# A change to a kernel

A Trainium2 kernel in Tile. Each change is traced through the code before it is run; then its result is given, and at the end why.

## The inputs

From the reference program:

~~~python
D_MODEL = 1024
BATCH = 1
SEQ = 512
DEPTH = 2
HEAD_DIM = 64
ROPE_DIM = HEAD_DIM // 4
ROPE_THETA = 500000.0
NORM_EPS = 1e-6
NEG_INF = -1e30
FORCE_SCORE = 1e6
MOBA_HEADS = D_MODEL // (2 * HEAD_DIM)
MOBA_BLOCK = 256
MOBA_TOPK = 3
MOBA_QCHUNK = 32
DIFF_HEADS = D_MODEL // (4 * HEAD_DIM)
DIFF_VDIM = 2 * HEAD_DIM
DIFF_QCHUNK = 128
MOBA_W = MOBA_HEADS * HEAD_DIM
DIFF_QK_W = DIFF_HEADS * 2 * HEAD_DIM
DIFF_V_W = DIFF_HEADS * DIFF_VDIM
EVEN_IN = 3 * MOBA_W + 2 * DIFF_QK_W + DIFF_V_W
EVEN_MIX = MOBA_W + DIFF_V_W
NSA_HEADS = D_MODEL // HEAD_DIM
NSA_GROUP = 4
NSA_KV_HEADS = NSA_HEADS // NSA_GROUP
CMP_BLOCK = 32
CMP_STRIDE = 16
CMP_HIDDEN = 256
SLC_BLOCK = 64
SLC_TOPN = 16
WINDOW = 512
NSA_QCHUNK = 16
NSA_Q_W = NSA_HEADS * HEAD_DIM
NSA_KV_W = NSA_KV_HEADS * HEAD_DIM
ODD_IN = NSA_Q_W + 6 * NSA_KV_W + 3 * NSA_HEADS
ODD_MIX = NSA_Q_W
MOE_GROUPS = 4
MOE_PER_GROUP = 4
MOE_EXPERTS = MOE_GROUPS * MOE_PER_GROUP
MOE_TOPK = 2
MOE_FF = 256
def setup_inputs(seed: int = 0) -> dict:
    key = jax.random.key(seed)
    ks = jax.random.split(key, 28)
    D = D_MODEL
    def nrm(k, shape, std):
        return jax.random.normal(k, shape, jnp.float32) * std
    return {
        'x': nrm(ks[0], (BATCH, SEQ, D), 1.0),
        'c': nrm(ks[1], (BATCH, D), 1.0),
        'norm1_g': 1.0 + nrm(ks[2], (DEPTH, D), 0.02),
        'norm2_g': 1.0 + nrm(ks[3], (DEPTH, D), 0.02),
        'final_g': 1.0 + nrm(ks[4], (D,), 0.02),
        'ada_w': nrm(ks[5], (DEPTH, D, 6 * D), 0.5 * D ** -0.5),
        'ada_b': nrm(ks[6], (DEPTH, 6 * D), 0.02),
        'ev_w_in': nrm(ks[7], (N_EVEN, D, EVEN_IN), D ** -0.5),
        'ev_w_out': nrm(ks[8], (N_EVEN, EVEN_MIX, D), EVEN_MIX ** -0.5),
        'ev_lambda': nrm(ks[9], (N_EVEN, 4, HEAD_DIM), 0.1),
        'ev_subln_g': 1.0 + nrm(ks[10], (N_EVEN, DIFF_VDIM), 0.02),
        'od_w_in': nrm(ks[11], (N_ODD, D, ODD_IN), D ** -0.5),
        'od_w_out': nrm(ks[12], (N_ODD, ODD_MIX, D), ODD_MIX ** -0.5),
        'od_cmp_pos': nrm(ks[13], (N_ODD, 2, CMP_BLOCK, HEAD_DIM), 0.1),
        'od_cmp_w1': nrm(ks[14], (N_ODD, 2, CMP_BLOCK * HEAD_DIM, CMP_HIDDEN), (CMP_BLOCK * HEAD_DIM) ** -0.5),
        'od_cmp_b1': nrm(ks[15], (N_ODD, 2, CMP_HIDDEN), 0.01),
        'od_cmp_w2': nrm(ks[16], (N_ODD, 2, CMP_HIDDEN, HEAD_DIM), CMP_HIDDEN ** -0.5),
        'od_cmp_b2': nrm(ks[17], (N_ODD, 2, HEAD_DIM), 0.01),
        'moe_wg': nrm(ks[18], (DEPTH, D, MOE_GROUPS), D ** -0.5),
        'moe_bg': nrm(ks[19], (DEPTH, MOE_GROUPS), 0.01),
        'moe_we': nrm(ks[20], (DEPTH, D, MOE_EXPERTS), D ** -0.5),
        'moe_be': nrm(ks[21], (DEPTH, MOE_EXPERTS), 0.01),
        'moe_w_gate': nrm(ks[22], (DEPTH, MOE_EXPERTS, D, MOE_FF), D ** -0.5),
        'moe_w_up': nrm(ks[23], (DEPTH, MOE_EXPERTS, D, MOE_FF), D ** -0.5),
        'moe_w_down': nrm(ks[24], (DEPTH, MOE_EXPERTS, MOE_FF, D), MOE_FF ** -0.5),
    }
def setup_inputs(seed=0):
    import zlib
    import numpy as np
    out = dict(_drawn_inputs(seed))
    spreads = {}
    factors = {'norm1_g': 8.0,
     'norm2_g': 3.867,
     'final_g': 8.384,
     'ev_lambda': 8.0,
     'ev_subln_g': 8.0,
     'od_cmp_pos': 5.939,
     'od_cmp_b1': 8.0,
     'od_cmp_b2': 26.249,
     'moe_bg': 7.323,
     'moe_be': 8.0}
    for name, (base, spread) in spreads.items():
        noise = np.random.default_rng([zlib.crc32(name.encode()), seed]).standard_normal(out[name].shape)
        drawn = base * np.exp(spread * noise) if base else spread * noise
        out[name] = jnp.asarray(drawn.astype(out[name].dtype))
    for name, factor in factors.items():
        out[name] = (out[name] * factor).astype(out[name].dtype)
    return out
~~~

## The kernel

This version passes the check below. Parts that the changes do not touch are left out, as marked.

~~~python
import math
from contextlib import ExitStack, contextmanager
import concourse.bass as bass
import concourse.tile as tile
from concourse import mybir
from concourse.masks import make_identity
from concourse._compat import with_exitstack
F32 = mybir.dt.float32
F32R = mybir.dt.float32r
BF = mybir.dt.bfloat16
I32 = mybir.dt.int32
AF = mybir.ActivationFunctionType
ALU = mybir.AluOpType
AX = mybir.AxisListType
D = 1024
S = 512
NT = 4
KC = 8
EPS = 1e-6
NEXP = 16
FF = 256
CAP = 96
SLOT_TILES = NEXP * CAP // 128
# ... lines 24 to 29 stand in the diff
WB = 5
QO = (0, 1)
BGP = 0
SCP = 0
LAMBDA_INIT = 0.8 - 0.6 * math.exp(-0.3 * 0)
@with_exitstack
def hybrid_kernel(ctx: ExitStack, tc: tile.TileContext, A: dict, out: bass.AP, dbg=None):
    nc = tc.nc
    PSUM = bass.MemoryType.PSUM
    def mkpool(name, side="left"):
        return tc.tile_pool(name=name, bufs=1, side=side, reuse_waits="tile")
    cst = ctx.enter_context(mkpool("cst"))
    wp = ctx.enter_context(mkpool("wp"))
    dr = ctx.enter_context(tc.tile_pool(name="dr", bufs=1, space=bass.MemoryType.DRAM))
    pp = ctx.enter_context(tc.tile_pool(name="pp", bufs=1, space=PSUM))
    def ps(tag, dt=F32):
        return pp.tile([128, 512], dt, name="ps" + tag, tag=tag, bufs={"S": 3, "P": 2, "T": 2, "O": 1}[tag])
# ... lines 47 to 51 left out
    def dump(name, ap):
        if dbg is not None and name in dbg:
            nc.sync.dma_start(dbg[name], ap)
    X = cst.tile([128, NT, D], F32, name="X")
    x = [X[:, i, :] for i in range(NT)]
    wr = cst.tile([128, KC, 20], F32, name="wr")
    br = cst.tile([128, 20], F32, name="br")
    g1 = cst.tile([128, D], F32, name="g1")
    idw = wp.tile([128, 4, 256], F32, name="w", tag="w", bufs=WB)[:, 0, :128]
# ... lines 61 to 64 left out
    identb = cst.tile([128, 128], BF, name="identb")
    nc.gpsimd.tensor_copy(identb, ident)
    onesb = cst.tile([128, 1], BF, name="onesb")
# ... lines 68 to 70 left out
    def load_const(name, shape, dt=F32):
        o = cst.tile(shape, dt, name="c_" + name)
        def load(pool):
# ... lines 74 to 76 left out
            tc.keep_in_program_order(nc.scalar.dma_start(t, A[name]))
            if dt != F32:
                nc.vector.tensor_copy(o, t)
        late.append(load)
# ... lines 81 to 83 left out
    cmask = load_const("k_cmask", [128, 128], BF)
    zmask = load_const("k_zmask", [128, NT])
    tri = load_const("k_tri", [128, 128], BF)
    iotas = load_const("k_iota", [128, CAP], BF)
    cmpmT = load_const("k_cmpmaskT", [128, S], BF)
# ... lines 89 to 97 left out
    def evac(o, i, n, which=None):
        ca, cd = n / 1.2 + 60, n / 0.96 + 65
        if which == "a" or (which is None and load["a"] + ca <= load["d"] + cd):
# ... lines 101 to 104 left out
            nc.vector.tensor_copy(o, i)
    ct = cst.tile([128, KC], F32, name="ct")
    nc.sync.dma_start(ct, A["c"].rearrange("a (p k) -> p (a k)", k=KC))
    ce = cst.tile([128, KC], F32, name="ce")
    nc.scalar.activation(ce, ct, AF.Exp, scale=-1.0)
    nc.vector.tensor_scalar(ce, ce, 1.0, None, op0=ALU.add)
    nc.vector.reciprocal(ce, ce)
    cs = cst.tile([128, KC, 32], F32, name="cs")
    nc.gpsimd.memset(cs, 0.0)
# ... lines 114 to 119 stand in the diff
        if rows == "p":
            v = src.rearrange("(p k) c -> p k c", k=KC)
        else:
            v = src.rearrange("(k p) c -> p k c", p=128)
        nc.sync.dma_start(t[:, :, o:o + n], v[:, 4 * q:4 * q + 4, c0:c0 + n])
        return t
    def ada_half(l, part, c, pool, keep=None):
        p = ps("S")
        ts = []
        for q in range(2):
            ts.append(raw_piece(A["ada_w"][l], q, part * D + c * 256, 256))
        for q in QO:
            for k in range(4):
                nc.tensor.matmul(p[32 * k:32 * k + 32, :256], cs[:, 4 * q + k, :], ts[q][:, k, :],
                                 start=(q == QO[0]), stop=(q == QO[1]), tile_position=(0, 32 * k))
        if keep is not None:
# ... lines 136 to 140 left out
    def mod_col(l, part, name, rows="(p k) -> p k"):
        t4 = wp.tile([128, 4, KC], F32, name="mc4", tag="mc4", bufs=1)
        for j in range(4):
            nc.sync.dma_start(t4[:, j, :], modp[l][part][j].rearrange(rows, k=KC))
        b = wp.tile([128, KC], F32, name="mcb", tag="mcb", bufs=2)
        nc.sync.dma_start(b, A["ada_b"][l, part * D:(part + 1) * D].rearrange(rows, k=KC))
        o = cst.tile([128, KC], F32, name=name)
# ... lines 148 to 150 left out
    def mod_affine(l, sh, sc, g_ap, nm, rows="(p k) -> p k"):
        g = wp.tile([128, KC], F32, name="mcg", tag="mcg", bufs=1)
        nc.sync.dma_start(g, g_ap.rearrange(rows, k=KC))
        s = mod_col(l, sc, f"s{nm}", rows)
        nc.vector.scalar_tensor_tensor(s, s, 1.0, g, op0=ALU.add, op1=ALU.mult)
        return s, mod_col(l, sh, f"b{nm}", rows)
    def mod_store(l, part, i):
        o = mod_col(l, part, f"g{l}_{part}")
        nc.sync.dma_start(modg[l][i].rearrange("a (p k) -> p (a k)", k=KC), o)
    def rstd_of(ms, n, count, eps=None, out=None):
        r = wp.tile([128, 4], F32, name="rstd", tag="rstd", bufs=3)
        nh = wp.tile([128, 4], F32, name="nh", tag="nh", bufs=3)
        nc.gpsimd.memset(nh, -0.5)
        if eps is None:
# ... lines 165 to 167 left out
        if out is None:
# ... lines 169 to 171 left out
    def normed(xs, ns):
        for i in range(NT):
            ms = wp.tile([128, 1], F32, name="ms", tag="ms", bufs=4)
            nc.scalar.activation(ns[i], xs[i], AF.Square, accum_out=ms)
            r = rstd_of(ms, 1, D)
            if i % 2:
                nc.gpsimd.tensor_scalar(ns[i], xs[i], r[:, 0:1], 1.0, op0=ALU.mult, op1=ALU.mult)
            else:
                nc.vector.tensor_scalar(ns[i], xs[i], r[:, 0:1], None, op0=ALU.mult)
    def split(hi, lo, src, n, pool_lo=False):
        nc.scalar.copy(hi, src)
        e = nc.gpsimd if pool_lo else nc.vector
        e.tensor_tensor(lo, src, hi.bitcast(F32), op=ALU.subtract)
        cost(n / 1.2 + 93, 0 if pool_lo else n / 0.96 + 65)
    def feat(ns, s, b, hi, lo, pool, ks=range(KC), rows="p"):
        for k in ks:
            t = ps("T")
            for i in range(NT):
                nc.tensor.transpose(t[:, i * 128:(i + 1) * 128],
                                    ns[i][:, k::KC] if rows == "p" else ns[i][:, k * 128:(k + 1) * 128], ident)
            f = pool.tile([128, S], F32, name="ftmp", tag="raw", bufs=2)
            nc.vector.tensor_scalar(f, t, s[:, k:k + 1], b[:, k:k + 1], op0=ALU.mult, op1=ALU.add)
            split(hi[:, k, :], lo[:, k, :], f, S, pool_lo=(k % 2 == 1))
    def product(xh, xl, cols, consume, pool, rows="p", scale=None, qs=(0, 1), pk=4, banks=("P", "S"), by_rows=False):
        n = sum(c[2] for c in cols)
        per = 2 if n <= 256 and not by_rows else 1
        held = []
        pk, sk = (pk, 2) if n <= 256 else (2, 1)
        banks = [ps(banks[0]) for _ in range(2)] + [ps(banks[1]) for _ in range(NT // per - 2)]
        def row(i, k):
# ... lines 202 to 204 left out
            for v, (xx, ww) in enumerate(((xh, wh), (xl, wh), (xh, wl))):
# ... lines 206 to 208 left out
        for q in qs:
            for h in range(4 // pk):
                w = wp.tile([128, 1024], F32, name="w", tag="w", bufs=WB)[:, :pk * n]
                w = w.rearrange("p (k c) -> p k c", c=n)
                o = 0
                for src, c0, m in cols:
                    v = src.rearrange("(p k) c -> p k c", k=KC) if rows == "p" else \
                        src.rearrange("(k p) c -> p k c", p=128)
# ... lines 217 to 219 left out
                for k4 in range(pk):
                    if k4 % sk == 0:
                        w2 = w[:, k4:k4 + sk]
                        if scale is not None:
                            nc.vector.tensor_tensor(w2, w2, scale[:, None, :].to_broadcast([128, sk, n]), op=ALU.mult)
# ... lines 225 to 229 left out
                    held.append((wh[:, k4 % sk], wl[:, k4 % sk]))
# ... lines 231 to 242 left out
    class Background:
# ... lines 244 to 246 left out
        def add(self, gen):
            self.q.append(gen)
# ... lines 249 to 262 left out
    def run(gen):
        for _ in gen:
            pass
    class Attn:
        def __init__(self, pool, top, rows):
            self.pool, self.top, self.rows = pool, top, rows
            self.hi = pool.tile([128, KC, S], F32R, name="hTh", tag="hTh", bufs=1)
            self.lo = top.tile([128, KC, S], F32R, name="hTl", tag="hTl", bufs=1)
        def proj(self, cols, consume, **how):
            return product(self.hi, self.lo, cols, consume, self.top, rows=self.rows, **how)
# ... lines 273 to 285 left out
        def q_tile(self):
            return self.pool.tile([128, 4, S], F32R, name="qT", tag="qT", bufs=2)
        def k_tile(self):
            return self.pool.tile([128, 4, 2, S], F32R, name="kT", tag="kT", bufs=2)
        def q_chunk(self, w, c0, qT, **how):
            pool = self.pool
            def use(i, p):
                raw = self.top.tile([128, 4, 64], F32, name="raw", tag="raw", bufs=2)
                nc.scalar.activation(raw, p.rearrange("p (h d) -> p h d", h=4), AF.Copy, scale=0.125)
                cost(300)
                self.rope(raw, i, 4)
                st = pool.tile([128, 4, 128], F32R, name="qst", tag="st", bufs=2)
                split(st[:, :, 0:64], st[:, :, 64:128], raw, 256)
                t = ps("T", F32R)
                for h in range(4):
                    nc.tensor.transpose(t[:, h * 128:(h + 1) * 128], st[:, h, :], identr)
                evac(qT[:, :, i * 128:(i + 1) * 128], t.bitcast(F32).rearrange("p (h t) -> p h t", h=4), 512)
            return self.proj([(w, c0, 256)], use, **how)
        def k_chunk(self, w, c0, kT):
            pool = self.pool
            def use(i, p):
# ... lines 307 to 309 left out
                st = pool.tile([128, 4, 192], F32R, name="kst", tag="st", bufs=2)
# ... lines 311 to 320 left out
        def scores(self, qh, kh):
            pool = self.pool
            sm = pool.tile([128, NT], F32, name="sm", tag="sm", bufs=6)
            P = []
# ... lines 325 to 328 left out
                    bank = ps("S")
# ... lines 330 to 364 left out
        t = [pool.tile([128, 2, S], F32, name="oT", tag="nrm", bufs=4) for _ in range(4)]
        return [t[k // 2][:, k % 2, :] for k in range(8)]
    def even_attn(l, bp, ns, ada, mlp):
        with mkpool(f"at{l}") as pool, mkpool(f"top{l}") as top:
            at = Attn(pool, top, "k")
            w = A["ev_w_in"][0]
            groups = [(1536, 2048, 2560), (1792, 2304, 2816), (0, 512, 1024), (256, 768, 1280)]
# ... lines 372 to 377 left out
            ct_ = ps("O")
# ... lines 379 to 390 left out
                p = ps("O")
# ... lines 392 to 421 left out
            oT = alloc_o(bp)
# ... lines 423 to 442 left out
            def moba_pair(hh, qT, kT, v):
                heads = []
                for h in (hh % 4, hh % 4 + 1):
                    P, sm = at.scores(qT[:, h], kT[:, h])
# ... lines 447 to 453 left out
                    o = ps("O")
# ... lines 455 to 475 left out
                o = ps("O")
# ... lines 477 to 503 left out
            for gi in range(4):
                na = N_ADA[gi + 1] if gi < 3 else len(ada)
                if gi < 3:
                    nxt, gens = group_proj(gi + 1)
# ... lines 508 to 531 left out
    def odd_attn(l, bp, ns, ada, mlp):
        s1, b1 = mod_affine(l, 0, 1, A["norm1_g"][l], f"a{l}")
        with mkpool(f"at{l}") as pool, mkpool(f"top{l}") as top:
# ... lines 535 to 548 left out
            def use_c(a):
                def use(i, p):
# ... lines 551 to 559 left out
            def compress(a):
                posr = small([16, 2, 64], "posr")
                nc.sync.dma_start(posr, A["od_cmp_pos"][0, a].rearrange("(h l) d -> l h d", h=2))
                pt = ps("O")
# ... lines 564 to 574 left out
                hid = ps("S")
# ... lines 576 to 588 left out
                nc.sync.dma_start(b1c, A["od_cmp_b1"][0, a].rearrange("(p o) -> p o", o=2))
# ... lines 590 to 598 left out
                nc.scalar.activation(ht, ht, AF.Tanh, scale=math.sqrt(2.0 / math.pi))
                nc.vector.scalar_tensor_tensor(ht, ht, 1.0, hx, op0=ALU.add, op1=ALU.mult)
                nc.vector.tensor_scalar(ht, ht, 0.5, None, op0=ALU.mult)
                if a == 0:
                    w2 = small([128, 2, 2, 64], "w2")
                    b2 = small([128, 1], "b2k")
                    for v in range(2):
                        nc.sync.dma_start(w2[:, :, v, :], A["od_cmp_w2"][0, a].rearrange("(p o) d -> p o d", o=2))
                        nc.sync.dma_start(b2[64 * v:64 * v + 64], A["od_cmp_b2"][0, a].rearrange("(d a) -> d a", a=1))
                    kc = ps("O")
# ... lines 609 to 615 left out
                else:
                    w2 = small([128, 2, 2, 64], "w2")
                    nc.sync.dma_start(w2[:, :, 0, :], A["od_cmp_w2"][0, a].rearrange("(p o) d -> p o d", o=2))
                    b2 = small([128, 64], "b2v")
                    nc.sync.dma_start(b2, A["od_cmp_b2"][0, a:a + 1].to_broadcast([128, 64]))
# ... lines 621 to 623 left out
                    for g in range(4):
                        vc = ps("O")
# ... lines 626 to 634 left out
            oT = alloc_o(bp)
            ksT, kwT = at.k_tile(), at.k_tile()
            def use_vw(i, p):
                evac(vw[:, i, :], p[:, :256], 256)
                nc.scalar.activation(gt[:, i, :], p[:, 256:304], AF.Exp, scale=-1.0)
# ... lines 640 to 646 left out
            def cmp_probs(g, qT):
                st = ps("S")
                nc.tensor.matmul(st, identb, cmpmT, start=True, stop=False, skip_group_check=True)
                for v in range(2):
                    for h in range(4):
                        nc.tensor.matmul(st[32 * h:32 * h + 32, :], cmpK[:, v, g * 32:g * 32 + 32].bitcast(F32),
                                         qT[:, h, :].bitcast(F32), start=False, stop=(v == 1),
                                         skip_group_check=True, tile_position=(0, 32 * h))
                ss = top.tile([128, S], F32, name="ss", tag="raw", bufs=2)
                evac(ss, st, 512)
# ... lines 657 to 675 left out
                pcT = pool.tile([128, S], F32, name="pcT", tag="pcT", bufs=2)
# ... lines 677 to 679 left out
            def finish_last(*next_pair):
                if pend:
                    g, h0, b, heads, v, pcT = pend.pop()
                    if b == 0:
                        acc[0] = ps("O")
# ... lines 685 to 688 left out
                    if b == 1:
                        for h in (h0, h0 + 1):
                            r0 = 64 * (h % 2)
                            n0 = slice(32 * h, 32 * h + 32)
                            nc.tensor.matmul(o[r0:r0 + 64, :], cmpV[n0, g, :], pcT[n0, :], start=False, stop=True,
                                             tile_position=(32 * h, r0))
                        evac(oT[(g * 4 + h0) // 2], o, 512)
                if next_pair:
                    pend.append(next_pair)
            acc = [None]
            def group(g, qT, per):
                pcT = cmp_probs(g, qT)
                for h0 in (0, 2):
                    for b, (kT, v) in enumerate(((ksT, vs), (kwT, vw))):
                        heads = []
                        for h in (h0, h0 + 1):
                            P, sm = at.scores(qT[:, h], kT[:, g])
                            bg.step(per)
                            nc.vector.reciprocal(sm, sm)
                            nc.vector.tensor_tensor(sm, sm, g3[:, :, g * 4 + h, 1 + b], op=ALU.mult)
                            at.normalise(P, sm)
                            heads.append(P)
# ... lines 711 to 713 left out
            for g in range(4):
                if g < 3:
                    nq = at.q_tile()
                    na = -(-len(ada) // (3 - g))
                    extra = [ada_units([ada.pop(0)], top) for _ in range(na)]
# ... lines 719 to 721 left out
                else:
                    mlp.prepare()
                    bg.add(out_half(l, A["od_w_out"][0], 0, oT, pool, "hTh", top))
# ... lines 725 to 731 left out
            for k in range(8):
                dump(f"oT{l}_{k}", oT[k])
            run(out_half(l, A["od_w_out"][0], 1, oT, top, "hTl", top, mlp))
    def out_half(l, w, half, oT, pool, tag, top, rt=None):
        o2 = pool.tile([128, 2, 4, S], F32R, name="o2", tag=tag, bufs=1)
        for k in range(4):
            split(o2[:, 0, k], o2[:, 1, k], oT[4 * half + k], S, pool_lo=(k % 2 == 1))
            yield
        for c in range(4):
            cc = slice(c * 256, (c + 1) * 256)
            def use(i, p):
# ... lines 743 to 746 left out
            last = rt is not None and c == 3
            for _ in product(o2[:, 0], o2[:, 1], [(w, c * 256, 256)], use, top, rows="k", scale=g1[:, cc],
                             qs=(half,), by_rows=last):
                yield
            if rt is not None:
# ... lines 752 to 758 left out
    def mixed(gens, extra, each=12):
        m, n = each * len(gens), len(extra)
        done = i = 0
        for g in gens:
            for _ in g:
                i += 1
                yield
                while done < n and done * m < i * n:
                    done += 1
                    for _ in extra.pop(0):
                        yield
        while extra:
            for _ in extra.pop(0):
                yield
    Lg = cst.tile([128, NT, 20], F32, name="L")
    place = cst.tile([128, NT, 5, 4], F32, name="place")
    goh = cst.tile([128, NT, 4], BF, name="goh")
    emb = cst.tile([128, NT, NEXP], BF, name="emb")
    rs4 = cst.tile([128, NT], F32, name="rs4")
    def chosen(a, at_most, op, rows=slice(0, NT)):
        n = rows.stop - rows.start
# ... lines 780 to 796 stand in the diff
            self.nD = dr.tile([S, D], F32, name=f"nD{l}")
            self.yD = dr.tile([2 * S, D], F32, name=f"yD{l}")
        def prepare(self):
            l = self.l
            nc.sync.dma_start(g1, modg[l][0].to_broadcast([128, D]))
            self.s2, self.b2 = mod_affine(l, 3, 4, A["norm2_g"][l], f"m{l}")
            sn, bn = mod_affine(l, 3, 4, A["norm2_g"][l], f"n{l}", "(k p) -> p k")
            nc.sync.dma_start(wr[:, :, 0:4], A["moe_wg"][l].rearrange("(k p) c -> p k c", k=KC))
            nc.sync.dma_start(wr[:, :, 4:20], A["moe_we"][l].rearrange("(k p) c -> p k c", k=KC))
            nc.sync.dma_start(br[:, 0:4], A["moe_bg"][l:l + 1].to_broadcast([128, 4]))
            nc.sync.dma_start(br[:, 4:20], A["moe_be"][l:l + 1].to_broadcast([128, 16]))
            p = ps("O")
            for k in range(KC):
                nc.tensor.matmul(p[:, :20], bn[:, k:k + 1].to_broadcast([128, 128]), wr[:, k, :],
                                 start=(k == 0), stop=(k == KC - 1))
            nc.vector.tensor_tensor(br, p[:, :20], br, op=ALU.add)
            nc.vector.tensor_tensor(wr, wr, sn[:, :, None].to_broadcast([128, KC, 20]), op=ALU.mult)
            self.msp = cst.tile([128, NT, 4], F32, name=f"msp{l}")
        def columns(self, c, pool):
            cc = slice(c * 256, (c + 1) * 256)
            nc.scalar.dma_start(self.nD.rearrange("(i p) c -> p i c", p=128)[:, :, cc], X[:, :, cc])
            if c == 3:
                return
            if c == 0:
                self.lp = ps("S")
            for i in range(NT):
                self.squares(i, c)
            for k in (2 * c, 2 * c + 1):
# ... lines 825 to 827 left out
                xr = pool.tile([128, S], F32, name="xr", tag="raw", bufs=2)
# ... lines 829 to 832 left out
        def squares(self, i, c):
            jk = ps("O")[:, :256]
            nc.scalar.activation(jk, x[i][:, c * 256:(c + 1) * 256], AF.Square, accum_out=self.msp[:, i, c:c + 1])
        def last(self, i, pool):
# ... lines 837 to 849 left out
            ms = wp.tile([128, 2], F32, name="ms2", tag="ms", bufs=4)
            nc.vector.tensor_reduce(ms, self.msp[:, two], axis=AX.X, op=ALU.add)
            r = rstd_of(ms, 2, D, out=rs4[:, two])
# ... lines 853 to 867 left out
    def moe(l, m):
        s2, b2, nD, yD = m.s2, m.b2, m.nD, m.yD
        W = {}
        with mkpool(f"mx{l}") as mp, mkpool(f"moe{l}", "right") as fp:
            def weights(e):
                if e not in W and e < NEXP:
                    W[e] = expert_weights(mp, l, e)
                return W.get(e)
            def sm(shape, name, dt=F32):
                return fp.tile(shape, dt, name=name)
            L, rs = Lg, rs4
            dump(f"L{l}", L)
            xg = [sm([128, D], f"xg{j}") for j in range(3)]
            for j in range(3):
                nc.gpsimd.memset(xg[j], 0.0)
# ... lines 883 to 889 left out
            eb = sm([128, NT, NEXP], "eb")
            chosen(eb, 1.0, ALU.is_equal)
            cod = sm([128, NT, NEXP, 2, 2], "cod", BF)
            nc.gpsimd.tensor_copy(cod, codes0[:, :, None, :, :].to_broadcast([128, NT, NEXP, 2, 2]))
            nc.vector.tensor_tensor(cod[:, :, :, 1, 0], eb, codes0[:, :, 1:2, 0].to_broadcast([128, NT, NEXP]), op=ALU.add)
            rsp, rsr = sm([128, NT, 3], "rsp", BF), sm([128, NT], "rsr")
            nc.gpsimd.tensor_copy(rsp[:, :, 0], rs[:, :NT])
            for q in (1, 2):
                nc.gpsimd.tensor_tensor(rsr, rs[:, :NT] if q == 1 else rsr, rsp[:, :, q - 1], op=ALU.subtract)
                nc.gpsimd.tensor_copy(rsp[:, :, q], rsr)
            rm = sm([128, NT, NEXP], "rm")
            nc.vector.scalar_tensor_tensor(rm, rk[:, 0:64].rearrange("p (i e) -> p i e", i=NT), 1.0, emb,
                                           op0=ALU.add, op1=ALU.mult)
            def indices(tb, ix, seg):
                e = tb.shape[1]
                t4 = fp.tile([128, 4, 2, 2], F32, name="t4", tag="t4", bufs=2)
                nc.vector.tensor_tensor(t4[:, :e], tb, seg[:, :, None, None].to_broadcast([128, e, 2, 2]), op=ALU.mult)
# ... lines 907 to 914 stand in the diff
                for k4 in range(4):
                    k = kk * 4 + k4
                    if kk:
                        nc.scalar.activation(xT[:, k, :], t[:, k4 * 128:(k4 + 1) * 128], AF.Identity,
                                             scale=s2[:, k:k + 1], bias=b2[:, k:k + 1])
# ... lines 920 to 929 stand in the diff
                        k = kk * 4 + k4
# ... lines 931 to 946 stand in the diff
                sT = fp.tile([128, 2, 128], F32, name="sT", tag="sT", bufs=2)
                nc.scalar.copy(sT, t[:, 0:256].rearrange("p (q s) -> p q s", q=2))
                ye = fp.tile([128, D], F32, name="ye", tag="ye", bufs=2)
# ... lines 950 to 959 stand in the diff
                        use(c, y)
                return ye
            def scatter(ye, ix):
                return nc.gpsimd.indirect_dma_start(out=yD[:, :],
                                                    out_offset=bass.IndirectOffsetOnAxis(ap=ix, axis=0),
                                                    in_=ye, in_offset=None, bounds_check=2 * S - 1, oob_is_err=False)
            OH, IX, RSL = {}, {}, {}
            PIECES = {0: ((0, 0, 0, 96), (1, 0, 96, 32)), 1: ((1, 32, 0, 64), (2, 0, 64, 64)),
                      2: ((2, 64, 0, 32), (3, 0, 32, 96))}
            SPAN = {0: (0, 2), 1: (1, 3), 2: (2, 4)}
            def place_tile(t):
                b, j = t // 3, t % 3
                OH[t] = fp.tile([128, NT, 128], BF, name="oh", tag="oh", bufs=5)
                for e, s0, o, n in PIECES[j]:
                    nc.vector.tensor_tensor(OH[t][:, :, o:o + n],
                                            rm[:, :, 4 * b + e:4 * b + e + 1].to_broadcast([128, NT, n]),
                                            iotas[:, None, s0:s0 + n].to_broadcast([128, NT, n]), op=ALU.is_equal)
                lo, hi = SPAN[j]
                cd = cod[:, :, 4 * b + lo:4 * b + hi]
                tb = ps("P" if t == 1 else "O")
                for i in range(NT):
                    nc.tensor.matmul(tb[:, 0:8], OH[t][:, i, :], cd[:, i].rearrange("p e c a -> p (e c a)"),
                                     start=(i == 0), stop=False, skip_group_check=True)
                    nc.tensor.matmul(tb[:, 8:11], OH[t][:, i, :], rsp[:, i, :], start=False, stop=(i == NT - 1),
                                     skip_group_check=True)
                IX[t] = sm([128, 2], f"ix{t}", I32)
                indices(tb[:, 0:8].rearrange("p (e c a) -> p e c a", e=2, c=2), IX[t], segm[:, j, lo:hi])
# ... lines 987 to 993 stand in the diff
                    nc.vector.tensor_scalar(oh0[:, i, o:o + n], iotas[:, s0:s0 + n], rm[:, i, e:e + 1], rs[:, i:i + 1],
                                            op0=ALU.is_equal, op1=ALU.mult)
            xT0 = fp.tile([128, KC, 128], F32, name="xT", tag="xT", bufs=2)
            for kk in range(2):
                t = ps("T")
                for k in range(4 * kk, 4 * kk + 4):
                    for i in range(NT):
                        nc.tensor.matmul(t[:, k % 4 * 128:(k % 4 + 1) * 128], x[i][:, k::KC], oh0[:, i, :],
                                         start=(i == 0), stop=(i == NT - 1))
                affine(t, xT0, kk)
            for t in range(4):
                place_tile(t)
            ea = sm([128, NT, NEXP], "ea")
            chosen(ea, 0.0, ALU.is_equal)
            gm = sm([128, NT, 5], "gm")
            L54 = L.rearrange("p i (b j) -> p i b j", j=4)
            nc.vector.tensor_reduce(gm, L54, axis=AX.X, op=ALU.max)
            ge = sm([128, NT, 4], "ge")
            nc.vector.tensor_tensor(ge, L[:, :, 0:4], gm[:, :, 0:1].to_broadcast([128, NT, 4]), op=ALU.subtract)
            nc.scalar.activation(ge, ge, AF.Exp)
            gw = sm([128, NT], "gw")
# ... lines 1015 to 1017 left out
            wv, wt = sm([128, NT, NEXP], "wv"), sm([128, NT, NEXP], "wt")
            m12 = sm([128, 2, NT], "m12")
            for q, o in enumerate((ea, eb)):
                nc.vector.tensor_tensor(wv, le, o, op=ALU.mult)
                nc.vector.tensor_reduce(m12[:, q], wv, axis=AX.X, op=ALU.add)
            e2 = sm([128, NT], "e2")
            nc.vector.tensor_tensor(e2, m12[:, 1], m12[:, 0], op=ALU.subtract)
            nc.scalar.activation(e2, e2, AF.Exp)
            w1 = sm([128, NT], "w1")
# ... lines 1027 to 1029 left out
            w2 = sm([128, NT], "w2")
            nc.vector.tensor_tensor(w2, w1, e2, op=ALU.mult)
            nc.vector.tensor_tensor(wv, ea, w1[:, :, None].to_broadcast([128, NT, NEXP]), op=ALU.mult)
            nc.vector.tensor_tensor(wt, eb, w2[:, :, None].to_broadcast([128, NT, NEXP]), op=ALU.mult)
            nc.vector.tensor_tensor(wv, wv, wt, op=ALU.add)
            wc = sm([128, NT, NEXP, 3], "wc", BF)
# ... lines 1036 to 1039 left out
            cmax = sm([128, 1], "cmax")
            nc.vector.tensor_reduce(cmax, rk[:, 64:80], axis=AX.X, op=ALU.max)
            cmaxi = sm([128, 1], "cmaxi", I32)
            nc.vector.tensor_copy(cmaxi, cmax)
            cnti = sm([128, NEXP], "cnti", I32)
            nc.vector.tensor_copy(cnti, rk[:, 64:80])
            g2 = g1
            nc.sync.dma_start(g2, modg[l][1].to_broadcast([128, D]))
            def slot_weight(tb, seg, tag="sw", bufs=3):
                e = tb.shape[1]
                t4 = fp.tile([128, 4, 3], F32, name="t5", tag="t5", bufs=2)
                nc.vector.tensor_tensor(t4[:, :e], tb, seg[:, :, None].to_broadcast([128, e, 3]), op=ALU.mult)
                o = fp.tile([128, 1], F32, name="sw", tag=tag, bufs=bufs)
                nc.vector.tensor_reduce(o, t4[:, :e], axis=AX.XY, op=ALU.add)
                return o
            def tile_weight(t, tag="sw", bufs=3):
                b, j = t // 3, t % 3
                lo, hi = SPAN[j]
                cd = wc[:, :, 4 * b + lo:4 * b + hi]
                tb = ps("O")
                for i in range(NT):
                    nc.tensor.matmul(tb[:, 0:6], OH[t][:, i, :], cd[:, i].rearrange("p e c -> p (e c)"),
                                     start=(i == 0), stop=(i == NT - 1))
                return slot_weight(tb[:, 0:6].rearrange("p (e c) -> p e c", e=2), segm[:, j, lo:hi], tag, bufs)
            tail = SLOT_TILES - 2
            scat = []
            def apart(st):
                for o in scat:
                    tc.declare_no_dep(st.ins, o.ins, reason="distinct rows")
# ... lines 1069 to 1100 stand in the diff
                tb = ps("O")
                for i in range(NT):
                    nc.tensor.matmul(tb[:, 0:4], oh[:, i, :],
                                     cod[:, i, bass.ds(e, 1)].rearrange("p e c a -> p (e c a)"),
                                     start=(i == 0), stop=False, skip_group_check=True)
                    nc.tensor.matmul(tb[:, 4:7], oh[:, i, :], rsp[:, i, :], start=False, stop=(i == NT - 1),
                                     skip_group_check=True)
                ix = fp.tile([128, 2], I32, name="ixr", tag="ixr", bufs=2)
                one = ones1[:, 0:1]
                indices(tb[:, 0:4].rearrange("p (e c a) -> p e c a", e=1, c=2), ix, one)
                rl = fp.tile([128, 1], F32, name="rl", tag="rl", bufs=2)
                nc.vector.tensor_reduce(rl, tb[:, 4:7], axis=AX.X, op=ALU.add)
                tb = ps("O")
                for i in range(NT):
                    nc.tensor.matmul(tb[:, 0:3], oh[:, i, :],
# ... lines 1116 to 1132 stand in the diff
                    split(y2[:, 0], y2[:, 1], y, 512)
                    for i in range(NT):
                        p = ps("T")
                        for v in range(2):
                            nc.tensor.matmul(p, oT[:, i * 128:(i + 1) * 128], y2[:, v], start=(v == 0), stop=(v == 1))
# ... lines 1138 to 1155 stand in the diff
    bp = bctx[0].__enter__()
    ns = [bp.tile([128, D], F32, name="nrm", tag="nrm", bufs=4) for _ in range(NT)]
    ada = [(0, p, c) for p in (2, 4, 3, 5) for c in range(4)]
    ada += [(1, p, c) for p in (1, 0) for c in range(4)]
    mlp = [Moe(l) for l in range(2)]
    even_attn(0, bp, ns, ada, mlp[0])
    bctx[0].__exit__(None, None, None)
    for i in range(NT):
        dump(f"xa0_{i}", x[i])
    mlp[0].run()
    bp = bctx[1].__enter__()
    ns = [bp.tile([128, D], F32, name="nrm", tag="nrm", bufs=4) for _ in range(NT)]
# ... lines 1168 to 1173 left out
    with mkpool("fin", "right") as pool:
        fg = pool.tile([128, D], F32, name="fg")
        nc.sync.dma_start(fg, A["final_g"].rearrange("(a d) -> a d", a=1).to_broadcast([128, D]))
        ns = [pool.tile([128, D], F32, name=f"fn{i}") for i in range(NT)]
# ... lines 1178 to 1181 left out
_INS = ['x', 'c', 'norm1_g', 'norm2_g', 'final_g', 'ada_w', 'ada_b', 'ev_w_in', 'ev_w_out', 'ev_lambda',
        'ev_subln_g', 'od_w_in', 'od_w_out', 'od_cmp_pos', 'od_cmp_w1', 'od_cmp_b1', 'od_cmp_w2',
        'od_cmp_b2', 'moe_wg', 'moe_bg', 'moe_we', 'moe_be', 'moe_w_gate', 'moe_w_up', 'moe_w_down']
def shape_constants():
    import numpy as np
    f = np.float32
    pos = np.arange(S, dtype=f)
# ... lines 1189 to 1197 left out
    q = np.arange(S)
# ... lines 1199 to 1203 left out
    k["k_iota"] = np.tile(p.astype(f)[None, :CAP] + 1, (128, 1))
# ... lines 1205 to 1213 left out
    g = (128 * np.arange(3)[None, :] + p[:, None]) // CAP
    k["k_seg"] = (g[:, :, None] == np.arange(4)[None, None, :]).astype(f)
    return k
def kernel(**inputs):
# ... lines 1218 to 1230 left out
    out = nc.dram_tensor("out_0_dram", (1, S, D), F32, kind="ExternalOutput").ap()
# ... lines 1232 to 1235 left out
~~~

## The check

Each version is built for the chip and then run in the instruction-level simulator with its race detector on. The run must end, and the outputs must be finite and agree with the reference within bounds. A version can fail by a data race, a semaphore race, a deadlock, NaN or inf, wrong values, a read of memory that it has not written, or a refusal by the build. The simulator fills memory that was never written with NaN and refuses most reads of bytes that still belong to an earlier tile. Tile gives a tile its slot at its first write; tiles of one tag take their slots in the order in which the code first writes them, while other ready work may be reordered; a deadlock over slots is found when the kernel is built. The race detector takes semaphore waits and drains, with what follows from them, as order. Queue order serves between TensorE's matmuls and transposes, except in the row-tile case below; on another engine it does not order a compute instruction's write after an earlier compute instruction's read, whatever the distance. It also counts as data races, when nothing orders them, two engines on one PSUM bank and 32-partition quadrant, reads included; two matmuls from different row tiles of one tiling mode into one bank and quadrant; and two Pool instructions in which different Q7 cores both read or both write the same 16 partitions, the cores being counted from each operand's start partition. A wait on an engine's compute instruction covers its earlier compute instructions. Most reads of SBUF or PSUM bytes last written under another tensor's name are refused, padding included.

## Change 1, to the kernel above

~~~diff
--- before.py
+++ after.py
@@ -24,6 +24,9 @@
 BIG = 8192.0
 N_ADA = (4, 10, 10, 0)
 PER = 3
+IF_AT = 5
+TAIL_AT = 8
+DNB = 4
 PER1 = 3
 BG3 = 70
 BG31 = 70
@@ -114,6 +117,8 @@
     nc.vector.tensor_tensor(cs[:, :, 0:1], ct[:, :, None], ce[:, :, None], op=ALU.mult)
     modp = [[dr.tile([4, D], F32, name=f"modp{l}_{p}") for p in range(6)] for l in range(2)]
     modg = [[dr.tile([1, D], F32, name=f"modg{l}_{p}") for p in range(2)] for l in range(2)]
+    def raw_tile():
+        return wp.tile([128, 4, 256], F32, name="w", tag="w", bufs=WB)
     def raw_piece(src, q, c0, n, o=0, t=None, rows="p"):
         if t is None:
             t = wp.tile([128, 4, 256], F32, name="w", tag="w", bufs=WB)
@@ -780,17 +785,14 @@
         nc.vector.scalar_tensor_tensor(a[:, rows].rearrange("p i (g j) -> p i g j", g=4), place[:, rows, 1:5, :],
                                        at_most, goh[:, rows, :, None].to_broadcast([128, n, 4, 4]), op0=op,
                                        op1=ALU.mult)
-    def expert_weights(pool, l, e, gu=None, dn=None):
-        wg_, wu_, wd_ = ((A[n][l, e] if isinstance(e, int) else
-                          A[n][l, bass.ds(e, 1)].rearrange("o a b -> (o a) b"))
-                         for n in ("moe_w_gate", "moe_w_up", "moe_w_down"))
-        if gu is None:
-            gu = pool.tile([128, 2, KC, FF], F32, name="gu", tag="gu", bufs=4)
-            dn = pool.tile([128, 2, D], F32, name="dn", tag="dn", bufs=3)
+    def expert_weights(pool, l, e):
+        wg_, wu_, wd_ = (A[n][l, e] for n in ("moe_w_gate", "moe_w_up", "moe_w_down"))
+        gu = pool.tile([128, 2, KC, FF], F32, name="gu", tag="gu", bufs=4)
+        dn = pool.tile([128, 2, D], F32, name="dn", tag="dn", bufs=DNB)
         nc.sync.dma_start(gu[:, 0], wg_.rearrange("(p k) f -> p k f", k=KC))
         nc.sync.dma_start(gu[:, 1], wu_.rearrange("(p k) f -> p k f", k=KC))
         nc.sync.dma_start(dn, wd_.rearrange("(p j) c -> p j c", j=2))
-        return gu, dn
+        return lambda k: gu[:, :, k, :], lambda f, c: dn[:, f, c * 512:(c + 1) * 512]
     class Moe:
         def __init__(self, l):
             self.l = l
@@ -907,8 +909,8 @@
                 t2 = fp.tile([128, 2], F32, name="t2", tag="t2", bufs=2)
                 nc.vector.tensor_reduce(t2, t4[:, :e].rearrange("p e c a -> p c e a"), axis=AX.XY, op=ALU.add)
                 nc.vector.tensor_scalar(ix, t2, BIG, None, op0=ALU.add)
-            def gather(ix, j):
-                nc.gpsimd.indirect_dma_start(out=xg[j], out_offset=None, in_=nD[:, :],
+            def gather(ix, to):
+                nc.gpsimd.indirect_dma_start(out=to, out_offset=None, in_=nD[:, :],
                                              in_offset=bass.IndirectOffsetOnAxis(ap=ix, axis=0),
                                              bounds_check=S - 1, oob_is_err=False)
             def affine(t, xT, kk):
@@ -920,10 +922,10 @@
                     else:
                         nc.vector.tensor_scalar(xT[:, k, :], t[:, k4 * 128:(k4 + 1) * 128], s2[:, k:k + 1],
                                                 b2[:, k:k + 1], op0=ALU.mult, op1=ALU.add)
-            def rows_T(j, rsl, tag="xT", bufs=2):
+            def rows_T(rows, rsl):
                 xs = fp.tile([128, D], F32, name="xs", tag="xs", bufs=1)
-                nc.scalar.activation(xs, xg[j], AF.Copy, scale=rsl)
-                xT = fp.tile([128, KC, 128], F32, name="xT", tag=tag, bufs=bufs)
+                nc.scalar.activation(xs, rows, AF.Copy, scale=rsl)
+                xT = fp.tile([128, KC, 128], F32, name="xT", tag="xT", bufs=2)
                 for kk in range(2):
                     t = ps("T")
                     for k4 in range(4):
@@ -931,16 +933,18 @@
                         nc.tensor.transpose(t[:, k4 * 128:(k4 + 1) * 128], xs[:, k::KC], ident)
                     affine(t, xT, kk)
                 return xT
-            def ffn(xT, groups, wcol, use):
+            def up(xT, groups):
                 hp = ps("S")
                 for k in range(KC):
-                    for q, (gu, dn) in enumerate(groups):
+                    for q, (gu, _) in enumerate(groups):
                         c = slice(32 * q, 32 * q + 32)
-                        nc.tensor.matmul(hp[c], xT[:, k, c], gu[:, :, k, :], start=(k == 0), stop=(k == KC - 1),
+                        nc.tensor.matmul(hp[c], xT[:, k, c], gu(k), start=(k == 0), stop=(k == KC - 1),
                                          tile_position=(0, 32 * q))
                 sg = fp.tile([128, FF], F32, name="sg", tag="sg", bufs=2)
                 nc.scalar.activation(sg, hp[:, 0:FF], AF.Silu)
                 nc.vector.tensor_tensor(sg, sg, hp[:, FF:2 * FF], op=ALU.mult)
+                return sg
+            def down(sg, groups, wcol, use):
                 t = ps("T")
                 for q in range(2):
                     nc.tensor.transpose(t[:, q * 128:(q + 1) * 128], sg[:, q::2], ident)
@@ -950,10 +954,10 @@
                 for c in range(2):
                     yp = ps("P")
                     for f in range(2):
-                        for q, (gu, dn) in enumerate(groups):
+                        for q, (_, dn) in enumerate(groups):
                             g = slice(32 * q, 32 * q + 32)
-                            nc.tensor.matmul(yp[g], sT[:, f, g], dn[:, f, c * 512:(c + 1) * 512], start=(f == 0),
-                                             stop=(f == 1), tile_position=(0, 32 * q))
+                            nc.tensor.matmul(yp[g], sT[:, f, g], dn(f, c), start=(f == 0), stop=(f == 1),
+                                             tile_position=(0, 32 * q))
                     y = ye[:, c * 512:(c + 1) * 512]
                     nc.vector.scalar_tensor_tensor(y, yp, wcol, g2[:, c * 512:(c + 1) * 512], op0=ALU.mult, op1=ALU.mult)
                     if use is not None:
@@ -987,7 +991,7 @@
                 RSL[t] = sm([128, 1], f"rsl{t}")
                 nc.vector.tensor_reduce(RSL[t], tb[:, 8:11], axis=AX.X, op=ALU.add)
                 if 0 < t < 4:
-                    gather(IX[t][:, 0:1], t % 3)
+                    gather(IX[t][:, 0:1], xg[t % 3])
             oh0 = fp.tile([128, NT, 128], F32, name="oh0", tag="xs", bufs=1)
             for i in range(NT):
                 for e, s0, o, n in PIECES[0]:
@@ -1069,32 +1073,10 @@
                 scat.append(st)
             def groups(t):
                 return [weights((4 * t + q) // 3) for q in range(4)]
-            for t in range(tail):
-                sw = tile_weight(t)
-                st = scatter(ffn(rows_T(t % 3, RSL[t]) if t else xT0, groups(t), sw, None), IX[t][:, 1:2])
-                apart(st)
-                if 0 < t < SLOT_TILES - 3:
-                    place_tile(t + 3)
-                    gather(IX[t + 3][:, 0:1], t % 3)
-            sws, ots = [], []
-            none = fp.tile([128, D], F32, name="ye", tag="ye", bufs=2)
-            nc.gpsimd.memset(none, 0.0)
-            for t in (tail, tail + 1):
-                apart(scatter(none, IX[t][:, 1:2]))
-                sws.append(tile_weight(t, "swl", 2))
-                groups(t)
-                ot = pp.tile([128, 512], BF, name="psO", tag="O", bufs=1)
-                for i in range(NT):
-                    nc.tensor.transpose(ot[:, i * 128:(i + 1) * 128], OH[t][:, i, :], identb)
-                ots.append(sm([128, S], f"oT{t}", F32R))
-                nc.vector.tensor_copy(ots[-1], ot)
-            xT = rows_T(tail % 3, RSL[tail], "xTl", 1)
-            T0 = mp.tile([128, 2, KC, FF], F32, name="gu", tag="gu", bufs=4)
-            T1 = mp.tile([128, 2, D], F32, name="dnf")
-            def overflow(e, r, gu, dn):
+            def overflow(e, r):
                 rr = fp.tile([128, NT, 1], F32, name="rr", tag="rr", bufs=2)
                 nc.vector.tensor_scalar(rr, rm[:, :, bass.ds(e, 1)], -float(CAP * r), None, op0=ALU.add)
-                oh = fp.tile([128, NT, 128], BF, name="oh", tag="oh", bufs=5)
+                oh = fp.tile([128, NT, 128], BF, name="oh", tag="ohx", bufs=1)
                 nc.vector.memset(oh, 0.0)
                 nc.vector.tensor_tensor(oh[:, :, 0:CAP], rr.to_broadcast([128, NT, CAP]),
                                         iotas[:, None, :CAP].to_broadcast([128, NT, CAP]), op=ALU.is_equal)
@@ -1116,17 +1098,61 @@
                                      wc[:, i, bass.ds(e, 1)].rearrange("p e c -> p (e c)"),
                                      start=(i == 0), stop=(i == NT - 1))
                 w = slot_weight(tb[:, 0:3].rearrange("p (e c) -> p e c", e=1), one)
-                gather(ix[:, 0:1], 0)
-                scatter(ffn(rows_T(0, rl), [(gu, dn)] * 4, w, None), ix[:, 1:2])
-            rv = nc.values_load(cmaxi[0:1, 0:1], min_val=0, max_val=S)
-            with tc.If(rv > CAP):
-                with tc.For_i(0, NEXP, 1) as e:
-                    re = nc.values_load(cnti[0:1, bass.ds(e, 1)], min_val=0, max_val=S)
-                    with tc.If(re > CAP):
-                        gu, dn = expert_weights(mp, l, e, T0, T1)
+                xo = fp.tile([128, D], F32, name="xo", tag="xo", bufs=1)
+                nc.vector.memset(xo, 0.0)
+                gather(ix[:, 0:1], xo)
+                src = [A[n][l, bass.ds(e, 1)].rearrange("o a b -> (o a) b")
+                       for n in ("moe_w_gate", "moe_w_up", "moe_w_down")]
+                pieces = []
+                for h in range(4):
+                    p = raw_tile()
+                    for j in range(2):
+                        v = src[j].rearrange("(p k) f -> p k f", k=KC)[:, 2 * h:2 * h + 2, :]
+                        nc.sync.dma_start(p.rearrange("p (j k) f -> p j k f", j=2)[:, j], v)
+                    pieces.append(p.rearrange("p (j k) f -> p j k f", j=2))
+                every = [(lambda k: pieces[k // 2][:, :, k % 2, :], None)] * 4
+                sg = up(rows_T(xo, rl), every)
+                ds = {}
+                def dn(f, c):
+                    if c not in ds:
+                        ds[c] = raw_tile().rearrange("p a b -> p (a b)").rearrange("p (f c) -> p f c", f=2)
+                        nc.sync.dma_start(ds[c], src[2].rearrange("(p j) c -> p j c", j=2)[:, :, c * 512:(c + 1) * 512])
+                    return ds[c][:, f]
+                scatter(down(sg, [(None, dn)] * 4, w, None), ix[:, 1:2])
+            def overflows():
+                rv = nc.values_load(cmaxi[0:1, 0:1], min_val=0, max_val=S)
+                with tc.If(rv > CAP):
+                    with tc.For_i(0, NEXP, 1) as e:
+                        re = nc.values_load(cnti[0:1, bass.ds(e, 1)], min_val=0, max_val=S)
                         for r in range(1, -(-S // CAP)):
                             with tc.If(re > CAP * r):
-                                overflow(e, r, gu, dn)
+                                overflow(e, r)
+            sws, ots = [], []
+            def prepare_tail():
+                none = fp.tile([128, D], F32, name="ye", tag="ye", bufs=2)
+                nc.gpsimd.memset(none, 0.0)
+                for t in (tail, tail + 1):
+                    apart(scatter(none, IX[t][:, 1:2]))
+                    sws.append(tile_weight(t, "swl", 2))
+                    ot = pp.tile([128, 512], BF, name="psO", tag="O", bufs=1)
+                    for i in range(NT):
+                        nc.tensor.transpose(ot[:, i * 128:(i + 1) * 128], OH[t][:, i, :], identb)
+                    ots.append(sm([128, S], f"oT{t}", F32R))
+                    nc.vector.tensor_copy(ots[-1], ot)
+            sg = up(xT0, groups(0))
+            for t in range(tail):
+                if t == TAIL_AT:
+                    prepare_tail()
+                sw = tile_weight(t)
+                nxt = up(rows_T(xg[(t + 1) % 3], RSL[t + 1]), groups(t + 1))
+                st = scatter(down(sg, groups(t), sw, None), IX[t][:, 1:2])
+                apart(st)
+                sg = nxt
+                if t + 4 < SLOT_TILES:
+                    place_tile(t + 4)
+                    gather(IX[t + 4][:, 0:1], xg[(t + 4) % 3])
+                if t == IF_AT:
+                    overflows()
             def combine(oT):
                 def use(c, y):
                     y2 = fp.tile([128, 2, 512], F32R, name="y2", tag="y2", bufs=2)
@@ -1138,18 +1164,18 @@
                         cc = slice(c * 512, (c + 1) * 512)
                         nc.vector.tensor_tensor(x[i][:, cc], p, x[i][:, cc], op=ALU.add)
                 return use
-            yts = [T0[:, 0].rearrange("p (a k) f -> p a (k f)", a=2), T0[:, 1].rearrange("p (a k) f -> p a (k f)", a=2),
-                   T1, T0[:, 0].rearrange("p (a k) f -> p a (k f)", a=2)]
             def add_rows(i):
-                y = yts[i]
-                nc.sync.dma_start(y, yD[i * 256:(i + 1) * 256, :].rearrange("(p a) c -> p a c", a=2))
-                nc.gpsimd.tensor_tensor(y[:, 0], y[:, 0], y[:, 1], op=ALU.add)
-                tc.keep_in_program_order(nc.vector.tensor_tensor(x[i], x[i], y[:, 0], op=ALU.add))
-            ffn(xT, groups(tail), sws[0], combine(ots[0]))
-            xT = rows_T((tail + 1) % 3, RSL[tail + 1])
+                y = [raw_tile().rearrange("p a b -> p (a b)") for _ in range(2)]
+                rows = yD[i * 256:(i + 1) * 256, :].rearrange("(p a) c -> p a c", a=2)
+                for a in range(2):
+                    nc.sync.dma_start(y[a], rows[:, a])
+                nc.gpsimd.tensor_tensor(y[0], y[0], y[1], op=ALU.add)
+                tc.keep_in_program_order(nc.vector.tensor_tensor(x[i], x[i], y[0], op=ALU.add))
+            nxt = up(rows_T(xg[(tail + 1) % 3], RSL[tail + 1]), groups(tail + 1))
+            down(sg, groups(tail), sws[0], combine(ots[0]))
             for i in range(NT):
                 add_rows(i)
-            ffn(xT, groups(tail + 1), sws[1], combine(ots[1]))
+            down(nxt, groups(tail + 1), sws[1], combine(ots[1]))
             for i in range(NT):
                 dump(f"x{l}_{i}", x[i])
     bctx = [mkpool(f"bp{l}", "right") for l in range(2)]
~~~

### Trace

1. Hunks, in diff order.
- Constants `IF_AT = 5`, `TAIL_AT = 8`, `DNB = 4`.
- `raw_tile` hands out a `w` slot (pool `wp`, 5 slots of 4 KiB).
- `expert_weights` loses its preset buffers, gives `dn` 4 slots and returns two lambdas.
- `gather` takes a destination tile. `rows_T` takes rows and always uses tag `xT` (2 slots).
- `ffn` splits into `up` (PSUM S, tag `sg`) and `down` (PSUM T and P, tags `sT`, `ye`).
- `place_tile` follows the new `gather` signature.
- The serial loop and tail block go. `overflow` gets `ohx`, `xo` and raw pieces, and `overflows` wraps the If.
- `prepare_tail` runs at t = 8, and the main loop is pipelined by one tile.
- `add_rows` loads two raw tiles, and the last two tiles are split into up and down.

2. Shapes of the weight views. Old: `gu[:, :, k, :]`, [128, 2, 256]. The static lambda is the same expression. In overflow, piece h holds `[:, 2 * h:2 * h + 2, :]` for j = 0, 1, and the reader takes `pieces[k // 2][:, :, k % 2, :]`. For k = 0 that is piece 0, row 0; k = 5 gives piece 2, row 1, which is 2*2+1 = 5; k = 7 gives piece 3, row 1. Both j halves are filled by DMA, so all 4 KiB are written before the matmuls. `dn(f, c)` gives `ds[c][:, f]`, [128, 512], from `(p j) c` with columns c*512 onward, equal to `dn[:, f, c*512:...]`. `pieces` and `ds` are locals of each call, so late binding does not mix calls. The name `ds` does not hide `bass.ds`, an attribute.

3. Do 6 raw tiles fit 5 `w` slots? Four pieces and `ds[0]` fill five; `ds[1]` needs a piece released. The pieces' last readers are the matmuls of `up(rows_T(xo, rl), every)`, written before `down`, so the release does not depend on `ds[1]`. Whether `idw`, also a `w` tile, is still held cannot be seen, since lines 61 to 64 are left out. With one held, four pieces would still fit, and both `ds` tiles would wait only on `up`.

4. Gather buffers. SLOT_TILES = 16*96/128 = 12 and tail = 10. Before the loop, tiles 1, 2, 3 go to `xg[1]`, `xg[2]`, `xg[0]`.
- t = 0: rows of tile 1 are read from `xg[1]`, then tile 4 is gathered into `xg[1]`.
- t = 4: tile 5 is read from `xg[2]`, then tile 8 goes into `xg[2]`.
- t = 7: tile 8 is read from `xg[2]`, tile 11 is gathered there, and `t + 4 < 12` stops after it.
- t = 9: tile 10 from `xg[1]`, filled at t = 6. After the loop, tile 11 from `xg[2]`.

Each read precedes the overwrite in code, and rows skipped by the bounds check keep finite older data, from `memset(xg[j], 0.0)` onward. `xo` gets its own memset before its gather, so skipped rows there are zero.

5. One-hot slots, 5 of tag `oh`. At t, `tile_weight(t)` reads OH[t] before `place_tile(t + 4)`, which takes the slot of OH[t-1], last read at t-1. At t = 8 `prepare_tail` needs OH[10] and OH[11], IX[10] and IX[11]; tile 11 was placed at t = 7. All are present. During the If at t = 5, OH[6..9] stay live, and overflow uses `ohx` instead.

6. Weight slots and the sync queue. At t, `groups(t + 1)` loads up to expert M = (4t+7)//3 before `down(t)`. To be loaded ahead of `down(t)`, as written, `dn(M)` needs dn(M-4) finished by down(t-1).
- t = 2: M = 5; expert 1 is last used by tile (3+2)//4 = 1. Satisfied.
- t = 3: M = 6; expert 2 ends at tile 2. Satisfied.
- t = 5: M = 9; expert 5 ends at tile 17//4 = 4. Satisfied.

The pattern repeats every three tiles. At t = 2 the live experts are 2, 3, 4, 5, exactly four, so DNB = 4 suffices. For `gu`, up(t) has already finished with its experts, which is looser.

7. `sg` has 2 slots. In the loop sg(t) and sg(t+1) are both live; up(t+2) is written after down(t) transposed sg(t). At t = 5, sg(6) stays held over the If, leaving one slot, while five unrolled `overflow(e, r)` each want one. Each overflow's `sg` is consumed by its own `down` before the next overflow's first write. Is reuse rotational, which would make r = 2 wait on sg(6)? Slots come from a free pool as tiles release, so the free one can be handed out again. What the builder does with a tile held across a dynamic loop is not printed, and this remains a small doubt.

8. Other tags across the If. xT(6) was consumed by up(6), `xs` too. `sw(5)` was consumed by down(5). `ye` has only scatter(5) and scatter(4) as outstanding readers, both issued earlier. PSUM S, P, T and O hold nothing across it. No deadlock is visible.

9. Scatter order on `yD`. `apart` drops edges between the listed scatters only. Each slot owns its own output row and empty slots fall out of bounds, so `none` (tiles 10, 11) and tiles 0 to 9 touch distinct rows. The overflow scatter is not in `scat`, so its tracked ordering stays. Now the last scatters before `add_rows` are tiles 8 and 9 rather than an If block. The Trainium skill's DMA page says nothing orders DMAs across engines except the completion semaphore, so `add_rows` must wait on every scatter. `declare_no_dep` names only scatter pairs, never the later read, so its edges are untouched by the printed lines. Whether the tracker keeps all overlapping writers once an edge is removed is not shown.

10. Rows of `yD`: tiles 10 and 11 receive zeros from `none`, the rest real values, so `add_rows` reads only written rows. `rows[:, a]` is [128, 1024], as is `y[a]`. Eight raw tiles over five slots: each pair is released by the Pool and Vector adds, which need only that pair. The Pool and Vector operands are SBUF, fp32, and start at partition 0.

11. The tail. After the loop `sg` is up(10); `nxt` is up(11), then `down(sg, groups(tail), sws[0], combine(ots[0]))` and `down(nxt, ..., sws[1], combine(ots[1]))`. The indices match. `none` takes a `ye` slot between ye(7) and ye(8), and both its scatters precede ye(9). `swl` has two slots for two held weights.

12. PSUM in `up` and `down`: four column tiles q write separate quadrants of one bank, each with its own `start`. The Trainium skill's PSUM page makes the zero region bank by quadrant, so these groups do not clear one another. The read by Silu follows all of them through tracked dependencies.

13. Space. `xTl` (4 KiB) leaves and `xo` (4 KiB) comes; `dnf` (8 KiB) leaves and one `dn` slot (8 KiB) comes; `ohx` adds 1 KiB. Growth is 1 KiB; the total cannot be formed from the printed lines.

14. Weighing. No certain fault was found. Ranked doubts are a build deadlock over `sg` held across the If (step 7), a data race between `add_rows` and scatter 8 (step 9), then space. The riskiest new access is the gather into `xg[(t + 4) % 3]`, closed by `rows_T(xg[(t + 1) % 3], RSL[t + 1])` standing before it on the same tile. The forecast is a pass.

Verdict before the run: it passes the check (chance of passing: 71 in 100).

### Result

The version deadlocked.

~~~text
DeadlockException: Deadlock detected!
Tile mcg_11102 (needed by I-11103, InstDMACopy from kernel.py::158) is waiting for a slot of tag 'mcg' (without tag= or offset=, a tile's tag is its name) of pool 'wp' (bufs=1); all of that tag's slots are held by mcg_11079.
Tile mcb_11086 (needed by I-11087, InstDMACopy from kernel.py::151) is waiting for a slot of tag 'mcb' (without tag= or offset=, a tile's tag is its name) of pool 'wp' (bufs=2); all of that tag's slots are held by mcb_10860, mcb_9141.
Tile nh_7202 (needed by I-7203, InstMemset from kernel.py::168) is waiting for a slot of tag 'nh' (without tag= or offset=, a tile's tag is its name) of pool 'wp' (bufs=3); all of that tag's slots are held by nh_7178, nh_7186, nh_7194.
Tile oh_6684 (needed by I-6685, InstTensorTensor from kernel.py::978) is waiting for a slot of tag 'oh' (without tag= or offset=, a tile's tag is its name) of pool 'moe0' (bufs=5); all of that tag's slots are held by oh_5328, oh_5451, oh_5574, oh_5702, oh_6561.
Tile gu_6782 (needed by I-6784, InstDMACopy from kernel.py::792) is waiting for a slot of tag 'gu' (without tag= or offset=, a tile's tag is its name) of pool 'mx0' (bufs=4); all of that tag's slots are held by gu_5632, gu_6491, gu_6614, gu_6777.
Tile dn_6778 (needed by I-6781, InstDMACopy from kernel.py::794) is waiting for a slot of tag 'dn' (without tag= or offset=, a tile's tag is its name) of pool 'mx0' (bufs=4); all of that tag's slots are held by dn_5628, dn_5633, dn_6492, dn_6615.
Tile sg_5869 (needed by I-5739, BassTileConditionalBlock from kernel.py::1124) is waiting for a slot of tag 'sg' (without tag= or offset=, a tile's tag is its name) of pool 'moe0' (bufs=2); only 1 of that tag's slots is held (by sg_5670), but this control-flow block can't start until as many are free as its body uses.
If the tiles on a line above must be live at the same time, raise bufs= for their tag or give some of them another tag.
[cut]
~~~

## Trying a fix

Step 7 raised this fault and step 14 ranked it first. Its sg(6) is sg_5670 on the `sg` line: the block I-5739 needs both slots free, while `down` of tile 6 comes after `overflows()`. The body needs another tag; `xs`, dead by then, costs no space.

~~~diff
--- before.py
+++ after.py
@@ -934,5 +934,5 @@
                     affine(t, xT, kk)
                 return xT
-            def up(xT, groups):
+            def up(xT, groups, tag="sg", bufs=2):
                 hp = ps("S")
                 for k in range(KC):
@@ -941,5 +941,5 @@
                         nc.tensor.matmul(hp[c], xT[:, k, c], gu(k), start=(k == 0), stop=(k == KC - 1),
                                          tile_position=(0, 32 * q))
-                sg = fp.tile([128, FF], F32, name="sg", tag="sg", bufs=2)
+                sg = fp.tile([128, FF], F32, name="sg", tag=tag, bufs=bufs)
                 nc.scalar.activation(sg, hp[:, 0:FF], AF.Silu)
                 nc.vector.tensor_tensor(sg, sg, hp[:, FF:2 * FF], op=ALU.mult)
@@ -1112,5 +1112,5 @@
                     pieces.append(p.rearrange("p (j k) f -> p j k f", j=2))
                 every = [(lambda k: pieces[k // 2][:, :, k % 2, :], None)] * 4
-                sg = up(rows_T(xo, rl), every)
+                sg = up(rows_T(xo, rl), every, "xs", 1)
                 ds = {}
                 def dn(f, c):
~~~

The body no longer asks for an `sg` slot, so sg(6) may stay live over the block. In `overflow` the `xs` tile is last read by the transposes in `rows_T`, before `up` writes its result into that single slot, and `down` frees it before the next `rows_T`. Space is unchanged. The deadlock may have hidden a shortage of `w` slots or the race doubted in step 9, so the forecast is a pass with moderate doubt. Chance of passing: 77 in 100.

The patched version passed the check.

The run confirms the cure in the check; the patched version was not run on a chip. The pipelining, `IF_AT` and both `sg` slots stay. Inside the overflow body `sg` now shares the single `xs` slot, so the next `xs` waits for `down` to read it. A tag of its own, at a cost in space, or `overflows()` at a point where no `sg` is live, are other places to mend.

## Why change 1 failed

A control-flow block starts only once every tag that it draws on for new tiles alone has as many slots free as its body uses; the message gives that rule. A tile carried over the block, when its last reader has to come after the block, can never free its slot in time. Before the change, the If stood after the loop and each `ffn` call consumed its own `sg`, so both slots were free there.

On a chip. The build stops while the instructions are being ordered, so no program exists and nothing reaches a chip.

The trace in hindsight. Step 7 reached the place and closed it wrongly: "Slots come from a free pool as tiles release, so the free one can be handed out again." That treats the If body as ordinary interleaved code needing one slot at a time, whereas an If block is scheduled as one discrete unit. The code shows five unrolled `overflow(e, r)` calls drawing on a two-slot tag, with one slot carried across by `sg = nxt`. That was enough to see that the block might want both slots before it starts; the exact rule comes from the message.

Step 3 made the same slip with "With one held, four pieces would still fit": each `overflow` in the body draws six raw tiles from five `w` slots, so a `w` tile held across the block would keep it from starting too. Whether `idw` is held rests on left-out lines; the patched version builds, so no such shortage arose. Step 8's "No deadlock is visible" rested on step 7. Step 14 ranked this doubt first yet forecast a pass. Step 6's claim that four `dn` slots suffice is borne out: the patched version keeps `DNB = 4` and builds. The race doubted in step 9 did not appear, and the patch leaves those lines alone.

To carry over. When a change moves an If block into a pipelined loop, list every tile held across it that its body does not use and compare its tag's free slots with what the whole body uses, since the block needs them free before it starts.
